# A change to a kernel

A Trainium2 kernel in Tile for eight cores. Each change is traced through the code before it is run; then its result is given, and at the end why.

## The inputs

From the reference program:

~~~python
D_MODEL = 1024
BATCH = 1
SEQ = 512
DEPTH = 1
GRID_W = 64
CTX_LEN = 256
EPS = 1e-6
MLA_HEADS = 8
MLA_NOPE = 64
MLA_ROPE = 32
MLA_V_HEAD = 64
MLA_Q_LORA = 384
MLA_KV_LORA = 256
MLA_WIDTH = MLA_HEADS * MLA_V_HEAD
MLA_SCALE = (MLA_NOPE + MLA_ROPE) ** -0.5
ROPE_AXIS_DIM = MLA_ROPE // 2
ROPE_THETA = 10000.0
Q_BLOCK = 128
GLA_HEADS = 4
GLA_HEAD_K = 128
GLA_HEAD_V = 128
GLA_KEY = GLA_HEADS * GLA_HEAD_K
GLA_VALUE = GLA_HEADS * GLA_HEAD_V
GLA_QSCALE = GLA_HEAD_K ** -0.5
GATE_RANK = 16
GATE_NORM = 16.0
GLA_CHUNK = 64
D_FF = 2816
CONV_W = 3
IN_SPLITS = (MLA_Q_LORA, MLA_KV_LORA, MLA_ROPE, GLA_KEY, GLA_KEY, GLA_VALUE, GLA_VALUE, 2 * GATE_RANK, 2 * D_MODEL)
IN_COLS = sum(IN_SPLITS)
kernel_name = "hybrid_mla_gla_convglu_dit"
~~~

## The kernel

This version passes the check below. Parts that the changes do not touch are left out, as marked.

~~~python
import numpy as np
import ml_dtypes
from concourse import mybir
import concourse.bass as bass
BF = mybir.dt.bfloat16
F32 = mybir.dt.float32
FR = mybir.dt.float32r
ACT = mybir.ActivationFunctionType
ALU = mybir.AluOpType
AX = mybir.AxisListType
# ... lines 11 to 17 stand in the diff
    return {}
def _bf(a):
    return np.asarray(a, dtype=np.float32).astype(ml_dtypes.bfloat16)
def _consts():
    ident = np.eye(128, dtype=np.float32)
    blk = np.kron(np.eye(2), np.ones((64, 64)))
    per_dir = []
    s = np.arange(128)
    for d in range(2):
# ... lines 27 to 33 stand in the diff
        par = np.zeros((128, 2))
        par[:, d] = 1
        per_dir.append(np.concatenate([L / 16, U / 16, L, swap, tot / 16, par], axis=1))
    cdir = _bf(np.stack(per_dir))
    t = np.arange(512)
    row, col = (t // 64).astype(np.float64), (t % 64).astype(np.float64)
    inv = 10000.0 ** (-np.arange(0, 16, 2) / 16.0)
    ar, ac = row[:, None] * inv, col[:, None] * inv
    ang = np.concatenate([ar, ar, ac, ac], axis=1)
    tq = np.concatenate([np.cos(ang).T, np.sin(ang).T], axis=0)
    tk = np.zeros((8, 64, 96))
    for r in range(8):
        tk[r, :, :64] = tq[:, 64 * r:64 * r + 64]
        tk[r, :32, 64:] = 1.0
    return _bf(ident), cdir, tq.astype(np.float32), tk.astype(np.float32)
def kernel(tc, ins, outs):
    nc = tc.nc
    out = outs[0]
    V, S, P, T, SY = nc.vector, nc.scalar, nc.gpsimd, nc.tensor, nc.sync
    ident_np, cdir_np, tq_np, tk_np = _consts()
    ident_d = nc.inline_tensor(ident_np, name="c_ident")
    cdir_d = nc.inline_tensor(cdir_np, name="c_dir")
    tq_d = nc.inline_tensor(tq_np, name="c_tq")
    tk_d = nc.inline_tensor(tk_np, name="c_tk")
    ET = mybir.EngineType
    regs = [ET.SP, ET.Activation, ET.DVE]
    pid = nc.partition_id(engines=regs)
    dr = nc.snap(pid % 2, engines=regs)
    gh = nc.snap(pid // 2, engines=[ET.SP, ET.Activation])
    x, ctx = ins["x"][0], ins["ctx"][0]
    w_in, w_ada = ins["w_in"][0], ins["w_ada"][0]
    from contextlib import ExitStack
    with ExitStack() as es:
        sb = es.enter_context(tc.sbuf_pool(name="sb", bufs=1))
        wk = es.enter_context(tc.sbuf_pool(name="wk", bufs=2))
        ps = es.enter_context(tc.psum_pool(name="ps", bufs=1))
        def mm(name, shape=(128, 512), dt=F32):
            return ps.tile(list(shape), dt, name=name, tag="mm", bufs=4)
        def acc(name, shape=(128, 512), dt=F32):
            return ps.tile(list(shape), dt, name=name, tag="acc", bufs=2)
        def wide(name, shape=(128, 1024), dt=F32):
            return ps.tile(list(shape), dt, name=name, tag="wide", bufs=1)
        early = tc.sbuf_pool(name="early", bufs=1)
        pools = {"cur": early.__enter__()}
        def T_(shape, name, dt=BF):
            keep = name in PERSIST or pools["cur"] is None
            return (sb if keep else pools["cur"]).tile(list(shape), dt, name=name, tag=ALIAS.get(name, name))
        SYNC = mybir.DependencyInfo(mybir.DependencyClass.Sync, mybir.DependencyReason.DATA)
        def after(inst, name):
            tc.add_manual_dep(inst.ins, name, SYNC, reason="queue order")
        chain = []
        def ld(dst, src, depth=0, eng=None):
            i = (eng or SY).dma_start(out=dst, in_=src)
            if depth and len(chain) >= depth:
                after(i, chain[-depth].ins.name)
            chain.append(i)
# ... lines 90 to 109 stand in the diff
        vof = {}
        for nm, n in vec_src:
            a = ins[nm]
            a = a if len(a.shape) == 1 else a[0]
# ... lines 114 to 166 stand in the diff
        for t, nm, nk in ((wbg, "w_br_gla", 4), (wbm, "w_br_mla", 4), (wo, "w_out", 8)):
# ... lines 168 to 175 stand in the diff
        epst = sb.tile([128, 1], F32, name="epst")
        V.memset(epst[:], EPS)
        def rsqrt(dst, src, n=128):
# ... lines 179 to 189 stand in the diff
                for k in range(8):
                    T.matmul(pm[:, b, :], w[:, k, b * 128:(b + 1) * 128], sc[:, :, k], start=(k == 0), stop=False)
                T.matmul(pm[:, b, :], brow[:, boff + b * 128:boff + (b + 1) * 128], ones[0:1, 0:2], start=False, stop=True)
            return pm
        def bcast(dst, src, pattern, kind):
            with tc.collective(replica_groups=G8, shared_outs=[dst], sems=1) as cc:
                (rs,) = cc.sems
                inc = cc.remote_dma_broadcast_einops(dst, src, remote_sem=rs, **{kind: pattern})
                cc.wait_inc(rs, inc, acquire=[dst])
        pm1 = mod_part("a", wa1, 2, 0)
        ms1 = T_([128, 4], "ms1", F32)
# ... lines 201 to 206 stand in the diff
        V.tensor_copy(vec[:], pv[:])
# ... lines 208 to 425 stand in the diff
        u1 = T_([128, 512], "u1", F32)
        u2 = T_([128, 512], "u2", F32)
# ... lines 428 to 445 stand in the diff
        for j in range(6):
            pst = mm(f"pst{j}")
            T.matmul(pst[:], ka[:, j * 128:(j + 1) * 128], qa[:], start=True, stop=True)
            S.activation(pt_[:, j, :], pst[:], ACT.Exp, scale=float(96 ** -0.5))
            T.matmul(poo[:], vp[:, j, :], pt_[:, j, :], start=(j == 0), stop=(j == 5))
            T.matmul(psm[:], ones[:], pt_[:, j, :], start=(j == 0), stop=(j == 5))
        rc = T_([128, 512], "rc", F32)
        S.activation(rc[:], psm[:], ACT.Ln)
        S.activation(rc[:], rc[:], ACT.Exp, scale=-1.0)
        mls = T_([128, 8, 64], "mls")
# ... lines 456 to 474 stand in the diff
        for m in range(3):
            n = msz[m]
            pcw = mm(f"pcw{m}", (128, 10), BF)
            T.transpose(pcw[0:n, :], cw[:, m * 128:m * 128 + n], ident[0:10, 0:10])
            V.tensor_copy(cwT[0:n, m, :], pcw[0:n, :])
            for t in range(9):
                P.tensor_scalar(dg[0:n, m, t, :], ident[0:n, :], cwT[0:n, m, t:t + 1], None, ALU.mult)
        gp = T_([128, 3, 10, 66], "gp")
        P.memset(gp[:], 0.0)
        pm2 = mod_part("b", wa2, 4, 256)
        ms2 = T_([128, 4], "ms2", F32)
        V.tensor_copy(ms2[:], pm2[:, :, 0])
        mod2 = T_([128, 8, 4], "mod2", F32)
        bcast(mod2[:], ms2[:], "R p f -> S p R f", "repeat")
        m2 = mod2[:].rearrange("p r b -> p (r b)")
        gt1, sh2, sc2, gt2 = (m2[:, i * 8:(i + 1) * 8] for i in range(4))
        g2 = T_([128, 8], "g2", F32)
# ... lines 492 to 528 stand in the diff
        sqo = T_([128, 256], "sqo")
        S.activation(sqo[:], og[:], ACT.Square, scale=128 ** -0.5)
        pso = mm("pso", (128, 256))
# ... lines 532 to 538 stand in the diff
        for b in range(8):
            for k in range(4):
                T.matmul(pbg[:, b * 64:(b + 1) * 64], wbg[:, k, b * 128:(b + 1) * 128], yg[:, k * 64:(k + 1) * 64], start=(k == 0), stop=(k == 3))
        om = T_([128, 256], "om")
        mrv = mlr[:].rearrange("p (h d) f -> p h d f", d=2)
        V.tensor_tensor(om[:].rearrange("p (h f) -> p h f", h=4), mrv[:, :, 0, :], mrv[:, :, 1, :], ALU.add)
        pbm = mm("pbm")
        for b in range(8):
            for k in range(4):
                T.matmul(pbm[:, b * 64:(b + 1) * 64], wbm[:, k, b * 128:(b + 1) * 128], om[:, k * 64:(k + 1) * 64], start=(k == 0), stop=(k == 3))
# ... lines 549 to 563 stand in the diff
        def rms(xin, name):
            s_ = T_([128, 512], f"s_{name}")
            S.activation(s_[:], xin[:], ACT.Square, scale=1.0 / 32.0)
            p_ = mm(f"p_{name}", (128, 64))
            for b in range(8):
                T.matmul(p_[:], ones[:], s_[:, b * 64:(b + 1) * 64], start=(b == 0), stop=(b == 7))
            r_ = T_([128, 64], f"r_{name}", F32)
            rsqrt(r_[:], p_[:])
            return r_[:].unsqueeze(1).to_broadcast([128, 8, 64])
        r2 = rms(x1, "n2")
        h2f = T_([128, 512], "h2f", F32)
        h2 = T_([128, 512], "h2")
        V.tensor_tensor(v3(h2f), v3(x1), r2, ALU.mult)
        V.tensor_tensor(v3(h2f), v3(h2f), bc(g2[:]), ALU.mult)
        V.tensor_tensor(v3(h2), v3(h2f), bc(sh2), ALU.add)
        h2g = T_([128, 8, 8, 64], "h2g")
        bcast(h2g[:].rearrange("p r b f -> p r (b f)"), h2[:], "R p f -> S p R f", "repeat")
        gl = T_([128, 3, 512], "gl")
        ac = T_([128, 3, 512], "ac")
        for m in range(3):
            n = msz[m]
            pgt = mm(f"pgt{m}")
            for k in range(8):
                T.matmul(pgt[0:n, :], wug[:, k, m * 128:m * 128 + n], h2g[:, :, k, :], start=(k == 0), stop=(k == 7))
            S.copy(gp[0:n, m, 1:9, 1:65], pgt[0:n, :].rearrange("p (r f) -> p r f", f=64))
        for m in range(3):
            n = msz[m]
            pvl = mm(f"pvl{m}")
            for k in range(8):
                T.matmul(pvl[0:n, :], wuv[:, k, m * 128:m * 128 + n], h2g[:, :, k, :], start=(k == 0), stop=(k == 7))
            pcv = acc(f"pcv{m}")
# ... lines 595 to 597 left out
            S.activation(gl[0:n, m, :], pcv[0:n, :], ACT.Gelu, bias=cwT[0:n, m, 9:10])
            V.tensor_tensor(ac[0:n, m, :], pvl[0:n, :], gl[0:n, m, :], ALU.mult)
        pf = acc("pf")
        for h in range(2):
            dn = T_([128, 8, 4, 64], f"dn{h}")
            drr = T_([128, 8, 256], f"drr{h}")
            for bb in range(4):
                b = 4 * h + bb
                pdn = mm(f"pdn{b}")
                for m in range(3):
                    n = msz[m]
                    T.matmul(pdn[:], wd[0:n, m, b * 128:(b + 1) * 128], ac[0:n, m, :], start=(m == 0), stop=(m == 2))
                eng = S.copy if b % 2 else V.tensor_copy
                eng(dn[:, :, bb, :], pdn[:].rearrange("p (s f) -> p s f", f=64))
            bcast(drr[:], dn[:].rearrange("p s b f -> p s (b f)"), "R p S f -> S p R f", "rearrange")
            for r in range(8):
                T.matmul(pf[:, h * 256:(h + 1) * 256], ident[:], drr[:, r, :], start=(r == 0), stop=(r == 7))
        x2 = T_([128, 512], "x2", F32)
        V.tensor_tensor(v3(x2), v3(pf), bc(gt2), ALU.mult)
        V.tensor_tensor(x2[:], x2[:], x1[:], ALU.add)
        r3 = rms(x2, "n3")
        y = T_([128, 512], "y")
        V.tensor_tensor(v3(x2), v3(x2), r3, ALU.mult)
        V.tensor_tensor(v3(y), v3(x2), bc(vcol("final_g")), ALU.mult)
        pfo = mm("pfo", (64, 1024), BF)
        for b in range(8):
            T.transpose(pfo[:, b * 128:(b + 1) * 128], y[:, b * 64:(b + 1) * 64], ident[:])
        os_ = T_([64, 1024], "os_")
        V.tensor_copy(os_[:, 0:512], pfo[:, 0:512])
        S.copy(os_[:, 512:1024], pfo[:, 512:1024])
        oall = T_([64, 8, 1024], "oall")
        bcast(oall[:], os_[:], "R p f -> S p R f", "repeat")
        for q in range(4):
            (SY if q % 2 else S).dma_start(out=out[0, q * 128:(q + 1) * 128, :].rearrange("(r p) f -> p r f", p=64), in_=oall[:, 2 * q:2 * q + 2, :])
~~~

## The check

Each version is built for the chip and then run in the instruction-level simulator with its race detector on. The run must end, and the outputs must be finite and agree with the reference within bounds. A version can fail by a data race, a semaphore race, a deadlock, NaN or inf, wrong values, a read of memory that it has not written, or a refusal by the build. The simulator fills memory that was never written with NaN and refuses most reads of bytes that still belong to an earlier tile. Tile gives a tile its slot at its first write; tiles of one tag take their slots in the order in which the code first writes them, while other ready work may be reordered; a deadlock over slots is found when the kernel is built.

## Change 1, to the kernel above

~~~diff
--- before.py
+++ after.py
@@ -11,7 +11,7 @@
 G8 = [list(range(8))]
 EPS = 1e-6
 PERSIST = set(
-    "ident cdir vrow xo wgr wgt wbm wbg wo cw cwT ones sc brow wa2 vec hown gr_ mlr".split()
+    "ident vrow xo wbm wbg wo cw cwT ones sc brow wa2 vec gr_ mlr gtr wug wuv wd xT".split()
 )
 ALIAS = {"u1": "eb", "u2": "en"}
 def input_shard_spec():
@@ -27,7 +27,7 @@
         lower = (s[:, None] <= s[None, :]) if d == 0 else (s[:, None] >= s[None, :])
         L = lower * blk
         U = blk - L
-        swap = ident if d == 0 else np.roll(ident, 64, axis=1)
+        swap = ident
         tot = np.zeros((128, 2))
         tot[:64, 0] = 1
         tot[64:, 1] = 1
@@ -90,20 +90,18 @@
             return i
         wada_v = w_ada.rearrange("(p k) c -> p k c", k=8)
         win_v = w_in.rearrange("(k p) c -> p k c", p=128)
-        wlr = T_([128, 8, 768], "wlr")
-        xall = T_([128, 6, 1024], "xall")
-        wa1 = T_([128, 8, 256], "wa1")
         cvec = T_([128, 2, 8], "cvec")
         ld(cvec[:, 0, :], ins["c"][0].rearrange("(p k) -> p k", k=8))
         ld(cvec[:, 1, :], ins["c_ctx"].rearrange("(p k) -> p k", k=8))
+        wa1 = T_([128, 8, 256], "wa1")
+        brow = T_([1, 768], "brow")
         ld(wa1[:], wada_v[:, :, bass.ds(pid * 256, 256)], eng=S)
-        brow = T_([1, 768], "brow")
         ld(brow[:, 0:256], ins["b_ada"][:, bass.ds(pid * 256, 256)], eng=S)
+        xo = T_([96, 1024], "xo")
+        ld(xo[0:64, :], x[bass.ds(pid * 64, 64), :])
+        ld(xo[64:96, :], ctx[bass.ds(pid * 32, 32), :])
         ident = T_([128, 128], "ident")
-        ld(ident[:], ident_d[:, :])
-        xo = T_([96, 1024], "xo")
-        ld(xo[0:64, :], x[bass.ds(pid * 64, 64), :], eng=S)
-        ld(xo[64:96, :], ctx[bass.ds(pid * 32, 32), :], eng=S)
+        ld(ident[:], ident_d[:, :], eng=S)
         vrow = T_([30, 128], "vrow")
         vec_src = [("norm1_g", 8), ("q_norm_g", 3), ("kv_norm_g", 2), ("norm2_g", 8), ("final_g", 8), ("gla_norm_g", 1)]
         o = 0
@@ -114,53 +112,49 @@
             ld(vrow[o:o + n, :], a.rearrange("(k p) -> k p", p=128))
             vof[nm] = (o, n)
             o += n
+        wlr = T_([128, 8, 768], "wlr")
+        xall = T_([128, 6, 1024], "xall")
+        xt = [xall[:, j, :] for j in range(6)]
+        DEP = 2
+        del chain[:]
         ld(wlr[:, :, 384:640], win_v[:, :, 384:640])
         ld(wlr[:, :, 704:736], win_v[:, :, 640:672])
+        ld(wlr[:, :, 0:384], win_v[:, :, 0:384], DEP)
+        tk = T_([128, 96], "tk", F32)
+        ld(tk[64:128, :], tk_d[bass.ds(pid, 1), :, :].rearrange("a p c -> (a p) c"), DEP)
+        ld(xall[:, 4:6, :], ctx.rearrange("(j p) f -> p j f", p=128), DEP)
+        ld(xall[:, 0:2, :], x[0:256, :].rearrange("(j p) f -> p j f", p=128), DEP)
+        ld(xall[:, 2:4, :], x[256:512, :].rearrange("(j p) f -> p j f", p=128), DEP)
+        wkv = T_([128, 8, 256], "wkv")
+        wgl = T_([128, 8, 16], "wgl")
+        wq = T_([128, 8, 128], "wq")
+        ld(wgl[:], win_v[:, :, bass.ds(dr * 16 + 2720, 16)], DEP)
+        ld(wkv[:, :, 0:128], win_v[:, :, bass.ds(gh * 128 + 1184, 128)], DEP)
+        ld(wq[:], win_v[:, :, bass.ds(gh * 128 + 672, 128)], DEP)
+        wdec = T_([17, 128], "wdec")
+        ld(wdec[0:16, :], ins["gla_w_decay"][0][bass.ds(dr, 1), :, bass.ds(gh * 128, 128)].rearrange("a r c -> (a r) c"), DEP)
+        ld(wdec[16:17, :], ins["gla_b_decay"][0][bass.ds(dr, 1), bass.ds(gh * 128, 128)], DEP)
         cdir = T_([128, 516], "cdir")
-        ld(cdir[:], cdir_d[bass.ds(dr, 1), :, :].rearrange("a p c -> p (a c)"))
-        Lc, Uc, Mk, Sw = (cdir[:, i * 128:(i + 1) * 128] for i in range(4))
+        ld(cdir[:], cdir_d[bass.ds(dr, 1), :, :].rearrange("a p c -> p (a c)"), DEP)
+        Lc, Uc, Mk = (cdir[:, i * 128:(i + 1) * 128] for i in range(3))
         tot, par = cdir[:, 512:514], cdir[:, 514:516]
-        tk = T_([128, 96], "tk", F32)
-        ld(tk[64:128, :], tk_d[bass.ds(pid, 1), :, :].rearrange("a p c -> (a p) c"))
-        ld(wlr[:, :, 0:384], win_v[:, :, 0:384])
-        xt = [xall[:, j, :] for j in range(6)]
-        for j in (4, 5, 0, 1, 2, 3):
-            n = 4 if j < 4 else 2
-            jj = j if j < 4 else j - 4
-            src = x if j < 4 else ctx
-            ld(xt[j], src[bass.ds(dr * ((n - 1 - 2 * jj) * 128) + jj * 128, 128), :])
-        wkv = T_([128, 8, 272], "wkv")
-        wq = T_([128, 8, 128], "wq")
-        ld(wkv[:, :, 0:128], win_v[:, :, bass.ds(gh * 128 + 1184, 128)])
-        ld(wkv[:, :, 128:256], win_v[:, :, bass.ds(gh * 128 + 1696, 128)])
-        ld(wkv[:, :, 256:272], win_v[:, :, bass.ds(dr * 16 + 2720, 16)])
-        wdec = T_([17, 128], "wdec")
-        ld(wdec[0:16, :], ins["gla_w_decay"][0][bass.ds(dr, 1), :, bass.ds(gh * 128, 128)].rearrange("a r c -> (a r) c"))
-        ld(wdec[16:17, :], ins["gla_b_decay"][0][bass.ds(dr, 1), bass.ds(gh * 128, 128)])
-        ld(wq[:], win_v[:, :, bass.ds(gh * 128 + 672, 128)])
+        ld(wkv[:, :, 128:256], win_v[:, :, bass.ds(gh * 128 + 1696, 128)], DEP)
         wuq = T_([128, 3, 128], "wuq")
-        ld(wuq[:, :, 0:96], ins["w_uq"][0].rearrange("(k p) c -> p k c", p=128)[:, :, bass.ds(pid * 96, 96)])
+        ld(wuq[:, :, 0:96], ins["w_uq"][0].rearrange("(k p) c -> p k c", p=128)[:, :, bass.ds(pid * 96, 96)], DEP)
         wuk = T_([128, 2, 128], "wuk")
-        ld(wuk[:], ins["w_ukv"][0].rearrange("(k p) c -> p k c", p=128)[:, :, bass.ds(pid * 128, 128)])
+        ld(wuk[:], ins["w_ukv"][0].rearrange("(k p) c -> p k c", p=128)[:, :, bass.ds(pid * 128, 128)], DEP)
         tq = T_([128, 512], "tq", F32)
-        ld(tq[64:128, :], tq_d[:, :])
+        ld(tq[64:128, :], tq_d[:, :], DEP)
+        wgt = T_([128, 3, 8, 128], "wgt")
+        for g, c0 in enumerate((pid * 128 + 2752, pid * 128 + 3776, gh * 128 + 2208)):
+            ld(wgt[:, g, :, :], win_v[:, :, bass.ds(c0, 128)], DEP)
         cw = T_([10, 352], "cw")
-        ld(cw[0:9, :], ins["conv_w"][0].rearrange("a b c -> (a b) c")[:, bass.ds(pid * 352, 352)])
-        ld(cw[9:10, :], ins["conv_b"][:, bass.ds(pid * 352, 352)])
-        DEP = 3
-        ld(brow[:, 256:768], ins["b_ada"][:, bass.ds(pid * 512 + 2048, 512)])
+        ld(cw[0:9, :], ins["conv_w"][0].rearrange("a b c -> (a b) c")[:, bass.ds(pid * 352, 352)], DEP)
+        ld(cw[9:10, :], ins["conv_b"][:, bass.ds(pid * 352, 352)], DEP)
+        ld(brow[:, 256:768], ins["b_ada"][:, bass.ds(pid * 512 + 2048, 512)], DEP)
         wa2 = T_([128, 8, 512], "wa2")
         for q in range(2):
             ld(wa2[:, q * 4:q * 4 + 4, :], wada_v[:, q * 4:q * 4 + 4, bass.ds(pid * 512 + 2048, 512)], DEP)
-        wgs = []
-        def load_gate(q):
-            t = sb.tile([128, 8, 512], BF, name=f"wg{q}", tag="wg", bufs=3)
-            c0 = 2208 if q == 0 else 2240 + q * 512
-            for h in range(2):
-                ld(t[:, h * 4:h * 4 + 4, :], win_v[:, h * 4:h * 4 + 4, c0:c0 + 512], DEP)
-            wgs.append(t)
-        for q in range(3):
-            load_gate(q)
         wbg = T_([128, 4, 1024], "wbg")
         wbm = T_([128, 4, 1024], "wbm")
         wo = T_([128, 8, 1024], "wo")
@@ -168,8 +162,16 @@
             v = ins[nm][0].rearrange("(k p) c -> p k c", p=128)
             for q in range(0, nk, 2):
                 ld(t[:, q:q + 2, :], v[:, q:q + 2, :], DEP)
-        identf = T_([128, 128], "identf", F32)
-        V.tensor_copy(identf[:], ident[:])
+        wup_v = ins["w_up"][0].rearrange("(k p) c -> p k c", p=128)
+        wug = T_([128, 8, 352], "wug")
+        wuv = T_([128, 8, 352], "wuv")
+        for t, c0 in ((wug, 2816), (wuv, 0)):
+            for q in range(2):
+                ld(t[:, q * 4:q * 4 + 4, :], wup_v[:, q * 4:q * 4 + 4, bass.ds(pid * 352 + c0, 352)], DEP)
+        wd = T_([128, 3, 1024], "wd")
+        wdn = ins["w_down"][0]
+        ld(wd[:, 0:2, :], wdn[bass.ds(pid * 352, 256), :].rearrange("(k p) c -> p k c", p=128), DEP)
+        ld(wd[0:96, 2, :], wdn[bass.ds(pid * 352 + 256, 96), :], DEP)
         S.preload_act_table_set("natural_log_exp_and_others")
         ones = T_([128, 128], "ones")
         V.memset(ones[:], 1.0)
@@ -179,11 +181,13 @@
             S.activation(dst, src, ACT.Ln, bias=epst[0:n, :])
             S.activation(dst, dst, ACT.Exp, scale=-0.5)
         e = T_([128, 16], "silu_e", F32)
-        S.activation(e[:], cvec[:].rearrange("p c k -> p (c k)"), ACT.Exp, scale=-1.0)
+        cv = cvec[:].rearrange("p c k -> p (c k)")
+        V.tensor_scalar(e[:], cv, -80.0, None, ALU.max)
+        S.activation(e[:], e[:], ACT.Exp, scale=-1.0)
         V.tensor_scalar(e[:], e[:], 1.0, None, ALU.add)
         V.reciprocal(e[:], e[:])
         sc = T_([128, 2, 8], "sc")
-        V.tensor_tensor(sc[:].rearrange("p c k -> p (c k)"), cvec[:].rearrange("p c k -> p (c k)"), e[:], ALU.mult)
+        V.tensor_tensor(sc[:].rearrange("p c k -> p (c k)"), cv, e[:], ALU.mult)
         def mod_part(name, w, nblk, boff):
             pm = mm(f"pm_{name}", (128, nblk, 2))
             for b in range(nblk):
@@ -201,6 +205,17 @@
         V.tensor_copy(ms1[:], pm1[:].rearrange("p b c -> p (b c)"))
         mod1 = T_([128, 8, 4], "mod1", F32)
         bcast(mod1[:], ms1[:], "R p f -> S p R f", "repeat")
+        junko = wk.tile([96, 1024], BF, name="junko", tag="junk", bufs=2)
+        sso = T_([96, 2], "sso", F32)
+        S.activation(junko[:], xo[:], ACT.Square, scale=1.0 / 32.0, accum_out=sso[:, 0:1])
+        rsqrt(sso[:, 1:2], sso[:, 0:1], 96)
+        identf = T_([128, 128], "identf", F32)
+        V.tensor_copy(identf[:], ident[:])
+        xno = T_([96, 1024], "xno", F32)
+        V.tensor_scalar(xno[:], xo[:], sso[:, 1:2], None, ALU.mult)
+        pho = wide("pho", (128, 8, 128))
+        for k in range(8):
+            T.transpose(pho[:, k, 0:96], xno[:, k * 128:(k + 1) * 128], identf[0:96, 0:96])
         pv = mm("pv", (128, 30), BF)
         T.transpose(pv[:], vrow[:], ident[0:30, 0:30])
         vec = T_([128, 30], "vec", F32)
@@ -208,218 +223,166 @@
         def vcol(nm):
             o, n = vof[nm]
             return vec[:, o:o + n]
+        P.memset(wlr[:, :, 640:704], 0.0)
+        kr = wlr[:, :, 704:736].rearrange("p k (a h e) -> p k a h e", a=2, h=2)
+        ro = wlr[:, :, 736:768].rearrange("p k (a h e) -> p k a h e", a=2, h=2)
+        for a in range(2):
+            P.tensor_scalar(ro[:, :, a, 0, :], kr[:, :, a, 1, :], -1.0, None, ALU.mult)
+            P.tensor_copy(ro[:, :, a, 1, :], kr[:, :, a, 0, :])
+        pxo = mm("pxo", (128, 512), BF)
+        for k in range(8):
+            T.transpose(pxo[:, k * 64:(k + 1) * 64], xo[0:64, k * 128:(k + 1) * 128], ident[0:64, 0:64])
+        xT = T_([128, 512], "xT")
+        S.copy(xT[:], pxo[:])
         m1v = mod1[:].rearrange("p r (b c) -> p (r b) c", c=2)
         g1 = T_([128, 2, 8], "g1", F32)
         sh1 = T_([128, 2, 8], "sh1", F32)
         for c in range(2):
             V.scalar_tensor_tensor(g1[:, c, :], m1v[:, 8:16, c], 1.0, vcol("norm1_g"), ALU.add, ALU.mult)
             V.tensor_copy(sh1[:, c, :], m1v[:, 0:8, c])
-        ssq = T_([128, 6], "ssq", F32)
-        rs = T_([128, 6], "rs", F32)
-        xn = {}
-        for j in (4, 5, 0, 1, 2, 3):
-            junk = wk.tile([128, 1024], BF, name="junk", tag="junk", bufs=2)
-            if j % 2:
-                V.scalar_tensor_tensor(junk[:], xt[j], 1.0 / 1024.0, xt[j], ALU.mult, ALU.mult, accum_out=ssq[:, j:j + 1])
-            else:
-                S.activation(junk[:], xt[j], ACT.Square, scale=1.0 / 32.0, accum_out=ssq[:, j:j + 1])
-            rsqrt(rs[:, j:j + 1], ssq[:, j:j + 1])
-            t = xall[:, j, :]
-            V.tensor_scalar(t, xt[j], rs[:, j:j + 1], None, ALU.mult)
-            xn[j] = t
-        hl = T_([128, 8, 512], "hl")
-        hc = T_([128, 8, 256], "hc")
-        for k in range(8):
-            pl = mm(f"pl{k}")
-            for j in range(4):
-                T.matmul(pl[:, j * 128:(j + 1) * 128], xn[j][:, k * 128:(k + 1) * 128], Sw, start=True, stop=True)
-            V.tensor_scalar(hl[:, k, :], pl[:], g1[:, 0, k:k + 1], sh1[:, 0, k:k + 1], ALU.mult, ALU.add)
-            pc = mm(f"pc{k}", (128, 256))
-            for j in range(2):
-                T.matmul(pc[:, j * 128:(j + 1) * 128], xn[4 + j][:, k * 128:(k + 1) * 128], Sw, start=True, stop=True)
-            S.activation(hc[:, k, :], pc[:], ACT.Identity, scale=g1[:, 1, k:k + 1], bias=sh1[:, 1, k:k + 1])
         hown = T_([128, 8, 96], "hown")
-        junko = wk.tile([96, 1024], BF, name="junko", tag="junk", bufs=2)
-        sso = T_([96, 2], "sso", F32)
-        S.activation(junko[:], xo[:], ACT.Square, scale=1.0 / 32.0, accum_out=sso[:, 0:1])
-        rsqrt(sso[:, 1:2], sso[:, 0:1], 96)
-        xno = T_([96, 1024], "xno", F32)
-        V.tensor_scalar(xno[:], xo[:], sso[:, 1:2], None, ALU.mult)
-        pho = wide("pho", (128, 8, 128))
-        for k in range(8):
-            T.transpose(pho[:, k, 0:96], xno[:, k * 128:(k + 1) * 128], identf[0:96, 0:96])
         hof = T_([128, 8, 96], "hof", F32)
+        hlo = T_([128, 8, 96], "hlo")
         for c, (n0, n) in enumerate(((0, 64), (64, 32))):
             V.tensor_tensor(hof[:, :, n0:n0 + n], pho[:, :, n0:n0 + n], g1[:, c, :].unsqueeze(2).to_broadcast([128, 8, n]), ALU.mult)
             V.tensor_tensor(hof[:, :, n0:n0 + n], hof[:, :, n0:n0 + n], sh1[:, c, :].unsqueeze(2).to_broadcast([128, 8, n]), ALU.add)
-        hlo = T_([128, 8, 96], "hlo")
         S.copy(hown[:], hof[:])
         V.tensor_tensor(hlo[:], hof[:], hown[:], ALU.subtract)
-        P.memset(wlr[:, :, 640:704], 0.0)
-        kr = wlr[:, :, 704:736].rearrange("p k (a h e) -> p k a h e", a=2, h=2)
-        ro = wlr[:, :, 736:768].rearrange("p k (a h e) -> p k a h e", a=2, h=2)
-        for a in range(2):
-            V.tensor_scalar(ro[:, :, a, 0, :], kr[:, :, a, 1, :], -1.0, None, ALU.mult)
-            V.tensor_copy(ro[:, :, a, 1, :], kr[:, :, a, 0, :])
+        ssq = T_([128, 6], "ssq", F32)
+        rs = T_([128, 6], "rs", F32)
+        def xstat(j0):
+            for j in (j0, j0 + 1):
+                junk = wk.tile([128, 1024], BF, name="junk", tag="junk", bufs=2)
+                if j % 2:
+                    V.scalar_tensor_tensor(junk[:], xt[j], 1.0 / 1024.0, xt[j], ALU.mult, ALU.mult, accum_out=ssq[:, j:j + 1])
+                else:
+                    S.activation(junk[:], xt[j], ACT.Square, scale=1.0 / 32.0, accum_out=ssq[:, j:j + 1])
+            rsqrt(rs[:, j0:j0 + 2], ssq[:, j0:j0 + 2])
+            for j in (j0, j0 + 1):
+                V.tensor_scalar(xt[j], xt[j], rs[:, j:j + 1], None, ALU.mult)
+        xstat(4)
         plr = mm("plr", (128, 480))
-        for b in range(6):
+        for b in (3, 4, 5, 0, 1, 2):
             n = 64 if b < 3 else 96
             of = b * 64 if b < 3 else 192 + (b - 3) * 96
             for k in range(8):
                 T.matmul(plr[:, of:of + n], wlr[:, k, b * 128:(b + 1) * 128], hown[:, k, 0:n], start=(k == 0), stop=False)
                 T.matmul(plr[:, of:of + n], wlr[:, k, b * 128:(b + 1) * 128], hlo[:, k, 0:n], start=False, stop=(k == 7))
         sq = T_([128, 384], "sq")
+        S.activation(sq[:, 192:384], plr[:, 192:384], ACT.Square, scale=1.0 / 16.0)
         S.activation(sq[:, 0:192], plr[:, 0:192], ACT.Square, scale=384 ** -0.5)
-        S.activation(sq[:, 192:384], plr[:, 192:384], ACT.Square, scale=1.0 / 16.0)
         pss = mm("pss", (128, 160))
+        for b in range(2):
+            T.matmul(pss[:, 64:160], ones[:], sq[:, 192 + b * 96:288 + b * 96], start=(b == 0), stop=(b == 1))
         for b in range(3):
             T.matmul(pss[:, 0:64], ones[:], sq[:, b * 64:(b + 1) * 64], start=(b == 0), stop=(b == 2))
-        for b in range(2):
-            T.matmul(pss[:, 64:160], ones[:], sq[:, 192 + b * 96:288 + b * 96], start=(b == 0), stop=(b == 1))
         rlr = T_([128, 160], "rlr", F32)
         rsqrt(rlr[:], pss[:])
         qs = T_([128, 3, 64], "qs")
         kvs = T_([128, 3, 96], "kvs")
         P.memset(kvs[:, 2, :], 0.0)
-        for b in range(2):
-            V.scalar_tensor_tensor(kvs[:, b, :], plr[:, 192 + b * 96:288 + b * 96], vcol("kv_norm_g")[:, b:b + 1], rlr[:, 64:160], ALU.mult, ALU.mult)
         t1 = T_([128, 96], "t1", F32)
         t2 = T_([128, 96], "t2", F32)
         V.tensor_tensor(t1[64:96, :], plr[64:96, 384:480], tk[64:96, :], ALU.mult)
         V.tensor_tensor(t2[64:96, :], plr[96:128, 384:480], tk[96:128, :], ALU.mult)
         V.tensor_tensor(kvs[64:96, 2, :], t1[64:96, :], t2[64:96, :], ALU.add)
+        for b in range(2):
+            V.scalar_tensor_tensor(kvs[:, b, :], plr[:, 192 + b * 96:288 + b * 96], vcol("kv_norm_g")[:, b:b + 1], rlr[:, 64:160], ALU.mult, ALU.mult)
         for b in range(3):
             V.scalar_tensor_tensor(qs[:, b, :], plr[:, b * 64:b * 64 + 64], vcol("q_norm_g")[:, b:b + 1], rlr[:, 0:64], ALU.mult, ALU.mult)
         kvg = T_([128, 3, 8, 96], "kvg")
         bcast(kvg[:], kvs[:], "R p b f -> S p b R f", "repeat")
         qg = T_([128, 3, 8, 64], "qg")
         bcast(qg[:], qs[:], "R p b f -> S p b R f", "repeat")
+        xstat(0)
+        xstat(2)
+        hl = T_([128, 8, 512], "hl")
+        hc = T_([128, 8, 256], "hc")
+        pq = acc("pq")
+        pkT = acc("pkT")
+        pgl = wide("pgl", (16, 1024))
+        pls = {}
+        def h_trans(k):
+            pl = mm(f"pl{k}", (128, 512), BF)
+            pc = mm(f"pc{k}", (128, 256), BF)
+            for j in range(4):
+                T.transpose(pl[:, j * 128:(j + 1) * 128], xt[j][:, k * 128:(k + 1) * 128], ident[:])
+            for j in range(2):
+                T.transpose(pc[:, j * 128:(j + 1) * 128], xt[4 + j][:, k * 128:(k + 1) * 128], ident[:])
+            pls[k] = (pl, pc)
+        def h_mod(k):
+            pl, pc = pls[k]
+            for c, (dst, src) in enumerate(((hl[:, k, :], pl[:]), (hc[:, k, :], pc[:]))):
+                if (k + c) % 2 == 0:
+                    V.tensor_scalar(dst, src, g1[:, c, k:k + 1], sh1[:, c, k:k + 1], ALU.mult, ALU.add)
+                else:
+                    S.activation(dst, src, ACT.Identity, scale=g1[:, c, k:k + 1], bias=sh1[:, c, k:k + 1])
+        h_trans(0)
+        for k in range(8):
+            h_mod(k)
+            if k < 7:
+                h_trans(k + 1)
+            f = dict(start=(k == 0), stop=(k == 7))
+            T.matmul(pgl[:, 0:512], wgl[:, k, :], hl[:, k, :], **f)
+            T.matmul(pgl[:, 512:768], wgl[:, k, :], hc[:, k, :], **f)
+            T.matmul(pq[:], wq[:, k, :], hl[:, k, :], **f)
+            T.matmul(pkT[:], wkv[:, k, 0:128], hl[:, k, :], **f)
+        glT = T_([32, 768], "glT")
+        P.memset(glT[:], 1.0)
+        S.copy(glT[0:16, 512:768], pgl[:, 512:768])
+        V.tensor_copy(glT[0:16, 0:512], pgl[:, 0:512])
+        lsg = T_([128, 6, 128], "lsg")
+        ab = T_([128, 6, 128], "ab", F32)
+        vk = T_([128, 6, 256], "vk")
         def htile(j, k):
             return hl[:, k, j * 128:(j + 1) * 128] if j < 4 else hc[:, k, (j - 4) * 128:(j - 3) * 128]
-        order = [4, 5, 0, 1, 2, 3]
-        vk = T_([128, 6, 256], "vk")
-        v2 = T_([128, 6, 256], "v2")
-        P.memset(v2[:], 0.0)
-        glo = T_([128, 6, 16], "glo")
-        glT = T_([32, 768], "glT")
-        V.memset(glT[:], 1.0)
-        lsg = T_([128, 6, 128], "lsg")
-        ab = T_([128, 6, 128], "ab", F32)
-        ab2 = T_([128, 6, 128], "ab2", F32)
-        for j in order:
-            pk = mm(f"pk{j}", (128, 272))
-            for k in range(8):
-                T.matmul(pk[:], htile(j, k), wkv[:, k, :], start=(k == 0), stop=(k == 7))
-            S.copy(glo[:, j, :], pk[:, 256:272])
-            S.copy(vk[:, j, 0:128], pk[:, 0:128])
-            S.copy(vk[:, j, 128:256], pk[:, 128:256])
-            V.tensor_copy(v2[0:64, j, 0:128], pk[0:64, 128:256])
-            V.tensor_copy(v2[64:128, j, 128:256], pk[64:128, 128:256])
-            pt = mm(f"pt{j}", (16, 128), BF)
-            T.transpose(pt[:], glo[:, j, :], ident[:])
-            V.tensor_copy(glT[0:16, j * 128:(j + 1) * 128], pt[:])
-            pg = mm(f"pg{j}", (128, 128))
-            T.matmul(pg[:], glT[0:17, j * 128:(j + 1) * 128], wdec[:], start=True, stop=True)
-            V.tensor_scalar(ab[:, j, :], pg[:], 0.0, None, ALU.min)
-            V.scalar_tensor_tensor(ab2[:, j, :], ab[:, j, :], 2.0, pg[:], ALU.mult, ALU.subtract)
-            S.activation(ab2[:, j, :], ab2[:, j, :], ACT.Exp)
-            S.activation(ab2[:, j, :], ab2[:, j, :], ACT.Ln, bias=1.0)
-            V.tensor_tensor(lsg[:, j, :], ab[:, j, :], ab2[:, j, :], ALU.subtract)
-        vb = T_([128, 4, 128], "vb")
-        kd = T_([128, 6, 128], "kd")
-        dk = T_([128, 6, 128], "dk", F32)
-        dec = T_([128, 12], "dec", F32)
-        pdc = mm("pdc", (128, 12))
-        for j in order:
-            if j < 4:
-                S.copy(vb[:, j, :], vk[:, j, 128:256])
-            pu = mm(f"pu{j}", (128, 128))
-            T.matmul(pu[:], Uc, lsg[:, j, :], start=True, stop=True)
-            S.activation(dk[:, j, :], pu[:], ACT.Exp)
-            V.tensor_tensor(kd[:, j, :], vk[:, j, 0:128], dk[:, j, :], ALU.mult)
-            T.matmul(pdc[:, 2 * j:2 * j + 2], lsg[:, j, :], tot, start=True, stop=True)
-        S.activation(dec[:], pdc[:], ACT.Exp)
+        def decay_pair(j0):
+            pg = mm(f"pg{j0}", (128, 2, 128))
+            for i in range(2):
+                T.matmul(pg[:, i, :], glT[0:17, (j0 + i) * 128:(j0 + i + 1) * 128], wdec[:], start=True, stop=True)
+            a = ab[:, j0:j0 + 2, :]
+            S.activation(a, pg[:], ACT.Abs)
+            S.activation(a, a, ACT.Exp, scale=-1.0)
+            S.activation(a, a, ACT.Ln, bias=1.0)
+            V.scalar_tensor_tensor(lsg[:, j0:j0 + 2, :], pg[:], 0.0, a, ALU.min, ALU.subtract)
+        def kv_pair(j0):
+            pk = mm(f"pk{j0}", (128, 2, 256))
+            for i in range(2):
+                for k in range(8):
+                    T.matmul(pk[:, i, :], htile(j0 + i, k), wkv[:, k, :], start=(k == 0), stop=(k == 7))
+            V.tensor_copy(vk[:, j0:j0 + 2, :], pk[:])
+        for j0 in (4, 0, 2):
+            decay_pair(j0)
         pb = mm("pb")
         for j in range(4):
             T.matmul(pb[:, j * 128:(j + 1) * 128], lsg[:, j, :], Lc, start=True, stop=True)
         lnq = T_([128, 1], "lnq", F32)
-        V.memset(lnq[:], float(np.log(128.0 ** -0.5)))
+        P.memset(lnq[:], float(np.log(128.0 ** -0.5)))
         eb = T_([128, 512], "eb", F32)
         en = T_([128, 512], "en", F32)
         S.activation(eb[:], pb[:], ACT.Exp, bias=lnq[:])
         S.activation(en[:], pb[:], ACT.Exp, scale=-1.0)
-        qe = T_([128, 512], "qe")
-        ke = T_([128, 512], "ke")
-        pq = mm("pq")
-        for k in range(8):
-            T.matmul(pq[:], wq[:, k, :], hl[:, k, :], start=(k == 0), stop=(k == 7))
+        qe = T_([128, 512], "qe", FR)
+        ke = T_([128, 512], "ke", FR)
         V.tensor_tensor(qe[:], pq[:], eb[:], ALU.mult)
-        pkT = mm("pkT")
-        for k in range(8):
-            T.matmul(pkT[:], wkv[:, k, 0:128], hl[:, k, :], start=(k == 0), stop=(k == 7))
         V.tensor_tensor(ke[:], pkT[:], en[:], ALU.mult)
-        st = T_([128, 128], "st", F32)
-        sin = T_([128, 8, 128], "sin")
-        first = True
-        for j in order:
-            puu = mm(f"puu{j}", (128, 256))
-            T.matmul(puu[:], kd[:, j, :], v2[:, j, :], start=True, stop=True)
-            for c in range(2):
-                ch = 2 * j + c
-                if j < 4:
-                    S.copy(sin[:, ch, :], st[:])
-                if ch == 7:
-                    continue
-                if first:
-                    V.tensor_copy(st[:], puu[:, c * 128:(c + 1) * 128])
-                    first = False
-                else:
-                    V.scalar_tensor_tensor(st[:], st[:], dec[:, ch:ch + 1], puu[:, c * 128:(c + 1) * 128], ALU.mult, ALU.add)
-        at = T_([128, 4, 128], "at")
-        gs = T_([128, 8, 64], "gs")
-        po = acc("po")
-        for j in range(4):
-            pa = mm(f"pa{j}", (128, 128))
-            sl = slice(j * 128, (j + 1) * 128)
-            T.matmul(pa[:], ke[:, sl], qe[:, sl], start=True, stop=True)
-            V.tensor_tensor(at[:, j, :], pa[:], Mk, ALU.mult)
-            T.matmul(po[:, sl], vb[:, j, :], at[:, j, :], start=True, stop=False)
-            for c in range(2):
-                s2 = slice(j * 128 + c * 64, j * 128 + c * 64 + 64)
-                T.matmul(po[:, s2], sin[:, 2 * j + c, :], qe[:, s2], start=False, stop=(c == 1))
-        for i in range(8):
-            V.tensor_copy(gs[:, bass.ds(dr * (7 - 2 * i) + i, 1), :].rearrange("p a f -> p (a f)"), po[:, i * 64:(i + 1) * 64])
-        gr_ = T_([128, 8, 64], "gr_")
-        bcast(gr_[:], gs[:], "R p S f -> S p R f", "rearrange")
         wr = wuq[:, :, 64:96].rearrange("p k (a h e) -> p k a h e", a=2, h=2)
         wt = wuq[:, :, 96:128].rearrange("p k (a h e) -> p k a h e", a=2, h=2)
         for a in range(2):
-            V.tensor_scalar(wt[:, :, a, 0, :], wr[:, :, a, 1, :], -1.0, None, ALU.mult)
-            V.tensor_copy(wt[:, :, a, 1, :], wr[:, :, a, 0, :])
+            P.tensor_scalar(wt[:, :, a, 0, :], wr[:, :, a, 1, :], -1.0, None, ALU.mult)
+            P.tensor_copy(wt[:, :, a, 1, :], wr[:, :, a, 0, :])
         wvp = T_([128, 2, 128], "wvp")
         parf = T_([128, 2], "parf", F32)
-        V.tensor_copy(parf[:], par)
+        P.tensor_copy(parf[:], par)
         for k in range(2):
             for a in range(2):
-                V.tensor_scalar(wvp[:, k, a * 64:(a + 1) * 64], wuk[:, k, 64:128], parf[:, a:a + 1], None, ALU.mult)
+                P.tensor_scalar(wvp[:, k, a * 64:(a + 1) * 64], wuk[:, k, 64:128], parf[:, a:a + 1], None, ALU.mult)
         ka = T_([97, 768], "ka", FR)
         qa = T_([97, 512], "qa", FR)
-        V.memset(ka[96:97, :].bitcast(F32), 1.0)
+        P.memset(ka[96:97, :].bitcast(F32), 1.0)
         kvf = kvg[:].rearrange("p b r f -> p b (r f)")
-        for n0, n in ((0, 512), (512, 256)):
-            pkn = mm(f"pkn{n0}", (64, n))
-            for k in range(2):
-                T.matmul(pkn[:], wuk[:, k, 0:64], kvf[:, k, n0:n0 + n], start=(k == 0), stop=(k == 1))
-            S.copy(ka[0:64, n0:n0 + n], pkn[:])
-        V.tensor_copy(ka[64:96, :], kvf[64:96, 2, :])
-        vp = T_([128, 6, 128], "vp")
-        for j in range(6):
-            pvv = mm(f"pvv{j}", (128, 128))
-            for k in range(2):
-                T.matmul(pvv[:], kvf[:, k, j * 128:(j + 1) * 128], wvp[:, k, :], start=(k == 0), stop=(k == 1))
-            S.copy(vp[:, j, :], pvv[:])
+        qf = qg[:].rearrange("p b r f -> p b (r f)")
         pqq = mm("pqq")
-        qf = qg[:].rearrange("p b r f -> p b (r f)")
         for k in range(3):
             T.matmul(pqq[:], wuq[:, k, :], qf[:, k, :], start=(k == 0), stop=(k == 2))
         S.copy(qa[0:64, :], pqq[0:64, :])
@@ -428,18 +391,71 @@
         V.tensor_tensor(u1[64:96, :], pqq[64:96, :], tq[64:96, :], ALU.mult)
         V.tensor_tensor(u2[64:96, :], pqq[96:128, :], tq[96:128, :], ALU.mult)
         V.tensor_tensor(qa[64:96, :], u1[64:96, :], u2[64:96, :], ALU.add)
+        for n0, n in ((0, 512), (512, 256)):
+            pkn = mm(f"pkn{n0}", (64, n))
+            for k in range(2):
+                T.matmul(pkn[:], wuk[:, k, 0:64], kvf[:, k, n0:n0 + n], start=(k == 0), stop=(k == 1))
+            S.copy(ka[0:64, n0:n0 + n], pkn[:])
+        V.tensor_copy(ka[64:96, :], kvf[64:96, 2, :])
+        kv_pair(4)
         nm = T_([128, 4, 128], "nm")
         P.memset(nm[:], 0.0)
         nmf = T_([128, 4], "nmf", F32)
         pmr = acc("pmr")
-        for j in range(4):
+        def row_max(j):
             pw = wide(f"pw{j}", (128, 768))
             for n0, n in ((0, 512), (512, 256)):
                 T.matmul(pw[:, n0:n0 + n], qa[0:96, j * 128:(j + 1) * 128], ka[0:96, n0:n0 + n], start=True, stop=True)
             V.reduce_max(nmf[:, j:j + 1], pw[:], axis=AX.X)
             V.tensor_scalar(nm[:, j, 96:97], nmf[:, j:j + 1], -1.0, None, ALU.mult)
             T.matmul(pmr[:, j * 128:(j + 1) * 128], nm[:, j, :], ident[:], start=True, stop=True)
+        row_max(0)
+        kv_pair(0)
+        dk = T_([128, 6, 128], "dk", F32)
+        dec = T_([128, 12], "dec", F32)
+        kd = T_([128, 6, 128], "kd")
+        for j0, n in ((4, 2), (0, 4)):
+            pu = mm(f"pu{j0}", (128, n, 128))
+            for i in range(n):
+                T.matmul(pu[:, i, :], Uc, lsg[:, j0 + i, :], start=True, stop=True)
+            S.activation(dk[:, j0:j0 + n, :], pu[:], ACT.Exp)
+        pdc = mm("pdc", (128, 12))
+        for j in range(6):
+            T.matmul(pdc[:, 2 * j:2 * j + 2], lsg[:, j, :], tot, start=True, stop=True)
+        S.activation(dec[:], pdc[:], ACT.Exp)
+        row_max(1)
+        kv_pair(2)
+        V.tensor_tensor(kd[:], vk[:, :, 0:128], dk[:], ALU.mult)
+        row_max(2)
+        row_max(3)
         V.tensor_copy(qa[96:97, :], pmr[96:97, :])
+        vp = T_([128, 6, 128], "vp")
+        for j0 in (0, 3):
+            pvv = mm(f"pvv{j0}", (128, 3, 128))
+            for i in range(3):
+                for k in range(2):
+                    T.matmul(pvv[:, i, :], kvf[:, k, (j0 + i) * 128:(j0 + i + 1) * 128], wvp[:, k, :], start=(k == 0), stop=(k == 1))
+            S.copy(vp[:, j0:j0 + 3, :], pvv[:])
+        puc = mm("puc", (128, 4, 128))
+        pul = wide("pul", (128, 8, 128))
+        for ch in range(12):
+            j, h = ch // 2, slice((ch % 2) * 64, (ch % 2) * 64 + 64)
+            dst = pul[:, ch, :] if ch < 8 else puc[:, ch - 8, :]
+            T.matmul(dst, kd[h, j, :], vk[h, j, 128:256], start=True, stop=True)
+        sth = T_([128, 8, 128], "sth", FR)
+        st = T_([128, 2, 128], "st", F32)
+        def dyn(i, n):
+            return dr * (n - 1 - 2 * i) + i
+        V.tensor_copy(st[:, 0, :], puc[:, bass.ds(dyn(0, 4), 1), :].rearrange("p a f -> p (a f)"))
+        prev = st[:, 0, :]
+        for i in range(1, 4):
+            nxt = st[:, i % 2, :] if i < 3 else sth[:, bass.ds(dyn(0, 8), 1), :].rearrange("p a f -> p (a f)")
+            V.scalar_tensor_tensor(nxt, prev, dec[:, bass.ds(dyn(i, 4) + 8, 1)], puc[:, bass.ds(dyn(i, 4), 1), :].rearrange("p a f -> p (a f)"), ALU.mult, ALU.add)
+            prev = nxt
+        for i in range(7):
+            nxt = sth[:, bass.ds(dyn(i + 1, 8), 1), :].rearrange("p a f -> p (a f)")
+            V.scalar_tensor_tensor(nxt, prev, dec[:, bass.ds(dyn(i, 8), 1)], pul[:, bass.ds(dyn(i, 8), 1), :].rearrange("p a f -> p (a f)"), ALU.mult, ALU.add)
+            prev = nxt
         pt_ = T_([128, 6, 512], "pt_")
         poo = acc("poo")
         psm = acc("psm")
@@ -456,19 +472,42 @@
         V.tensor_tensor(mls[:].rearrange("p s f -> p (s f)"), poo[:], rc[:], ALU.mult)
         mlr = T_([128, 8, 64], "mlr")
         bcast(mlr[:], mls[:], "R p S f -> S p R f", "rearrange")
+        at = T_([128, 4, 128], "at")
+        gs = T_([128, 8, 64], "gs")
+        po = wide("po", (128, 512))
+        for j in range(4):
+            pa = mm(f"pa{j}", (128, 128))
+            sl = slice(j * 128, (j + 1) * 128)
+            T.matmul(pa[:], ke[:, sl], qe[:, sl], start=True, stop=True)
+            V.tensor_tensor(at[:, j, :], pa[:], Mk, ALU.mult)
+            T.matmul(po[:, sl], vk[:, j, 128:256], at[:, j, :], start=True, stop=False)
+            for c in range(2):
+                s2 = slice(j * 128 + c * 64, j * 128 + c * 64 + 64)
+                T.matmul(po[:, s2], sth[:, 2 * j + c, :], qe[:, s2], start=False, stop=(c == 1))
+        V.tensor_copy(gs[:].rearrange("p s f -> p (s f)"), po[:])
+        gr_ = T_([128, 8, 64], "gr_")
+        bcast(gr_[:], gs[:], "R p S f -> S p R f", "rearrange")
+        gts = T_([128, 8, 3, 64], "gts")
+        gm = T_([128, 2, 512], "gm", F32)
+        for g in (2, 0, 1):
+            pgt_ = mm(f"pgt_{g}")
+            for k in range(8):
+                T.matmul(pgt_[:], wgt[:, g, k, :], hl[:, k, :], start=(k == 0), stop=(k == 7))
+            m = gm[:, g % 2, :]
+            V.tensor_scalar(m, pgt_[:], -80.0, None, ALU.max)
+            S.activation(m, m, ACT.Exp, scale=-1.0)
+            S.activation(m, m, ACT.Ln, bias=1.0)
+            dst = gts[:, :, g, :]
+            if g < 2:
+                S.activation(dst, m.rearrange("p (s f) -> p s f", f=64), ACT.Exp, scale=-1.0)
+            else:
+                S.activation(m, m, ACT.Exp, scale=-1.0)
+                V.scalar_tensor_tensor(dst, pgt_[:].rearrange("p (s f) -> p s f", f=64), vcol("gla_norm_g"), m.rearrange("p (s f) -> p s f", f=64), ALU.mult, ALU.mult)
+        gtr = T_([128, 8, 3, 64], "gtr")
+        bcast(gtr[:].rearrange("p r g f -> p r (g f)"), gts[:].rearrange("p s g f -> p s (g f)"), "R p S f -> S p R f", "rearrange")
         early.__exit__(None, None, None)
         late = es.enter_context(tc.sbuf_pool(name="late", bufs=1, reuse_waits="tile"))
         pools["cur"] = late
-        wup_v = ins["w_up"][0].rearrange("(k p) c -> p k c", p=128)
-        wug = T_([128, 8, 352], "wug")
-        wuv = T_([128, 8, 352], "wuv")
-        for t, c0 in ((wug, 2816), (wuv, 0)):
-            for q in range(2):
-                ld(t[:, q * 4:q * 4 + 4, :], wup_v[:, q * 4:q * 4 + 4, bass.ds(pid * 352 + c0, 352)], DEP)
-        wd = T_([128, 3, 1024], "wd")
-        wdn = ins["w_down"][0]
-        ld(wd[:, 0:2, :], wdn[bass.ds(pid * 352, 256), :].rearrange("(k p) c -> p k c", p=128), DEP)
-        ld(wd[0:96, 2, :], wdn[bass.ds(pid * 352 + 256, 96), :], DEP)
         cwT = T_([128, 3, 10], "cwT", F32)
         dg = T_([128, 3, 9, 128], "dg")
         msz = [128, 128, 96]
@@ -492,37 +531,8 @@
         V.scalar_tensor_tensor(g2[:], sc2, 1.0, vcol("norm2_g"), ALU.add, ALU.mult)
         def bc(ap):
             return ap.unsqueeze(2).to_broadcast([128, 8, 64])
-        def sigmoid(dst, src, n):
-            m = late.tile([128, n], F32, name=f"sgm{n}", tag="sgm", bufs=2)
-            V.tensor_scalar(m[:], src, 0.0, None, ALU.min)
-            V.scalar_tensor_tensor(dst, m[:], 2.0, src, ALU.mult, ALU.subtract)
-            S.activation(dst, dst, ACT.Exp)
-            S.activation(dst, dst, ACT.Ln, bias=1.0)
-            V.tensor_tensor(dst, m[:], dst, ALU.subtract)
-            S.activation(dst, dst, ACT.Exp)
-        sgr = T_([128, 256], "sgr", F32)
-        pgr = mm("pgr", (128, 256))
-        for b in range(4):
-            for k in range(8):
-                T.matmul(pgr[:, b * 64:(b + 1) * 64], wgs[0][:, k, b * 128:(b + 1) * 128], hown[:, k, 0:64], start=(k == 0), stop=(k == 7))
-        sigmoid(sgr[:], pgr[:], 256)
-        V.tensor_tensor(sgr[:], sgr[:], pgr[:], ALU.mult)
-        V.tensor_scalar(sgr[:], sgr[:], vcol("gla_norm_g"), None, ALU.mult)
-        sg = T_([128, 2, 512], "sg", F32)
-        load_gate(3)
-        load_gate(4)
-        for h in range(2):
-            pgg = mm(f"pgg{h}")
-            for b in range(8):
-                for k in range(8):
-                    c0 = (b % 4) * 128
-                    T.matmul(pgg[:, b * 64:(b + 1) * 64], wgs[1 + h * 2 + b // 4][:, k, c0:c0 + 128], hown[:, k, 0:64], start=(k == 0), stop=(k == 7))
-            sigmoid(sg[:, h, :], pgg[:], 512)
-        pxo = mm("pxo", (128, 512), BF)
-        for k in range(8):
-            T.transpose(pxo[:, k * 64:(k + 1) * 64], xo[0:64, k * 128:(k + 1) * 128], ident[0:64, 0:64])
-        xT = T_([128, 512], "xT")
-        V.tensor_copy(xT[:], pxo[:])
+        def v3(t):
+            return t[:].rearrange("p (b f) -> p b f", f=64)
         og = T_([128, 256], "og", F32)
         grv = gr_[:].rearrange("p (h d) f -> p h d f", d=2)
         V.tensor_tensor(og[:].rearrange("p (h f) -> p h f", h=4), grv[:, :, 0, :], grv[:, :, 1, :], ALU.add)
@@ -532,7 +542,7 @@
         T.matmul(pso[:], ones[:], sqo[:], start=True, stop=True)
         ro_ = T_([128, 256], "ro_", F32)
         rsqrt(ro_[:], pso[:])
-        V.tensor_tensor(og[:], og[:], sgr[:], ALU.mult)
+        V.tensor_tensor(og[:].rearrange("p (h f) -> p h f", h=4), og[:].rearrange("p (h f) -> p h f", h=4), gtr[:, 0:8:2, 2, :], ALU.mult)
         yg = T_([128, 256], "yg")
         V.tensor_tensor(yg[:], og[:], ro_[:], ALU.mult)
         pbg = mm("pbg")
@@ -549,15 +559,13 @@
         mg = T_([128, 512], "mg", F32)
         mg2 = T_([128, 512], "mg2", F32)
         mgb = T_([128, 512], "mgb")
-        V.tensor_tensor(mg2[:], pbg[:], sg[:, 1, :], ALU.mult)
-        V.tensor_tensor(mg[:], pbm[:], sg[:, 0, :], ALU.mult)
+        V.tensor_tensor(v3(mg2), v3(pbg), gtr[:, :, 1, :], ALU.mult)
+        V.tensor_tensor(v3(mg), v3(pbm), gtr[:, :, 0, :], ALU.mult)
         V.tensor_tensor(mgb[:], mg[:], mg2[:], ALU.add)
         pmx = mm("pmx")
         for b in range(8):
             for k in range(8):
                 T.matmul(pmx[:, b * 64:(b + 1) * 64], wo[:, k, b * 128:(b + 1) * 128], mgb[:, k * 64:(k + 1) * 64], start=(k == 0), stop=(k == 7))
-        def v3(t):
-            return t[:].rearrange("p (b f) -> p b f", f=64)
         x1 = T_([128, 512], "x1", F32)
         V.tensor_tensor(v3(x1), v3(pmx), bc(gt1), ALU.mult)
         V.tensor_tensor(x1[:], x1[:], xT[:], ALU.add)
~~~

### Trace

1. The diff in order.
- PERSIST drops `cdir`, `hown`, `wgr` and adds `gtr wug wuv wd xT`. `swap` becomes `ident`.
- Loads are reordered with `DEP = 2` after `del chain[:]`. `xall` now comes in natural order; `wkv` shrinks to 256 columns; `wgl` and `wgt` are new; `wug/wuv/wd` load early.
- The silu clamps at -80.
- The own-token block, `pxo/xT` and the `ro` writes (now on `P`) move up.
- `xstat`, `h_trans` and `h_mod` are new. `pq`, `pkT` take tag `acc` and `pgl` takes `wide`.
- `decay_pair` and `kv_pair` work in pairs. `qe`, `ke` and `sth` are float32r. `row_max` is interleaved.
- `puc` (`mm`) and `pul` (`wide`) hold chunk states; `v2` is gone. `st/sth` recur with `dr`-dependent indices.
- `po` moves to `wide`. Gates become `gts/gtr` with a broadcast. Late gate code is removed.

2. Names and lifetimes. After `early.__exit__`, are early tiles still read? The late code reads `gtr`, `gr_`, `mlr`, `xT`, `wug`, `wuv`, `wd`, `vec`, `ident`, `ones`, `cw`, `sc`, `brow`, `wa2`, `wbg`, `wbm`, `wo`, all listed in PERSIST, and `epst`, a tile of `sb`. `hl`, `gts` and `cdir` are last used before the exit. `hown` has no late reader now. Closed by the PERSIST string.

3. Space. `sb` loses 3 x 8192 bytes of gate buffers, `hown` 1536 and `cdir` 1032. It gains `wug`, `wuv` 5632 each, `wd` 6144, `xT` 1024, `gtr` 3072, together 21504. The early pool loses `v2`, `ab2`, `qe/ke`-sized pieces and more, against `gts` 3072, `gm` 4096, 2048 extra in `sth` and `qe/ke` doubling by 2048. No dangerous growth. PSUM: four `mm` banks, two `acc`, two for `wide`, which is eight.

4. Slots. `wide` is written in the order pho, pgl, pw0 to pw3, pul, po. `pho` ends at the `hof` multiply, `pgl` at the two `glT` copies, each `pw` at its `reduce_max`, `pul` at the `sth` chain. `acc`: pq, pkT, pmr, poo, psm, then pcv0 to pcv2 and pf. `pmr` needs `pq` released by `qe`, `poo` needs `pkT` released by `ke`, `psm` needs `pmr` released by the copy to `qa[96:97]`, which `pst0` needs as well. For `mm`, can `pl1` wait on something behind it? Four slots hold plr, pss, pl0, pc0; `pl1` needs one of them free, and the readers of `plr` and `pss` depend only on earlier work. No cycle.

5. Loads. With `DEP = 2` each load depends on the one two before it, always backwards, so the chain cannot close on itself. `wgl` reads 16 columns at `dr*16+2720`; the splits give 2720 for the ranks, 2208 for the GLA gate and 2752 for the two wide gates, which fits `wgt`. `wkv` columns 0:128 and 128:256 are both loaded.

6. Direction. Tokens are no longer reversed; is the scan still right for `dr = 1`? `dyn(i, n) = dr*(n-1-2i)+i` gives i for 0 and n-1-i for 1. Context: first chunk `dyn(0,4)`, then i=1,2 into `st`, i=3 into `sth[dyn(0,8)]`. Main: i=0 writes `dyn(1,8)`, i=3 writes `dyn(4,8)`, i=6 writes `dyn(7,8)`. With `dr = 1` these are slots 6, 3 and 0, so all eight are filled before `po`. The decay column `+8` addresses context chunks. Within a chunk, `L` already has the `s >= s` form for d=1. `gs` then needs no reordering.

7. Arithmetic. `lsg = min(x,0) - ln(1+exp(-|x|))` is log-sigmoid. The gates use exp of at most 80, finite in float32; then Ln with bias 1, then Exp of the negative, which is the sigmoid. The `g == 2` line multiplies by `pgt_` and the per-partition norm weight, as the old code did. `gtr[:, 0:8:2, 2, :]` selects ranks 0, 2, 4, 6, which are heads 0 to 3. `gm[:, 0]` is shared by g=2 and g=0, a tracked reuse.

8. Operands. New `P` instructions touch `wlr`, `wuq`, `wuk`, `wvp`, `parf`, `cdir`, `glT`, `lnq` and `ka`, all SBUF. Each VectorE instruction on PSUM has one PSUM tensor input (`pg` with `a`, `pul` with `prev`). Both operands of `ke`/`qe` and `sth`/`qe` are float32r. `dr` is snapped for DVE. The `glT` memset covers row 16 before the 17-row matmul.

9. Accumulation bits. `pk` runs k=0..7 for i=0 to its end before i=1 opens. `plr` and `pss` also finish one group before the next. `pgl` runs two interleaved groups, columns 0:512 and 512:768, in different 2 KiB banks. `pq` and `pkT` have a bank each. No open sum loses its bits.

10. The state matmuls. The old code used `kd[:, j, :]` with 128 rows against the zero-filled `v2`. The new lines are `h = slice((ch % 2) * 64, (ch % 2) * 64 + 64)` and `T.matmul(dst, kd[h, j, :], vk[h, j, 128:256], start=True, stop=True)`. At ch=0 the contraction uses partitions 0-63 and writes `pul[:, 0, :]`, bytes 0-511. At ch=1 it uses partitions 64-127 and writes `pul[:, 1, :]`, bytes 512-1023, the same bank. A middle trip, ch=4 and 5, writes bytes 2048-3071, both in the second bank. The last, ch=10 and 11, writes `puc` slots 2 and 3, one bank. All outputs span 128 partitions, so every quadrant is shared.

11. Does anything order ch=0 before ch=1? Their row groups are disjoint, so the array may run them together. The Trainium skill's PSUM page says that different row tiles may not access one PSUM bank at the same time, that software must synchronise them, and that such writes raise the collision error. Tile gives two TensorE instructions on one tile queue order only, which it names as insufficient across row tiles. The skill's TensorE page has matmuls start and end in program order, but with starts about 4 ns apart for distinct row groups, so their writes overlap. No wait stands between the two: `kd` and `vk` are complete before ch=0, and no other engine touches `pul` between them. The pair remains unordered.

12. Elsewhere the same pattern is absent: in `mod_part` the one-row bias matmul shares row 0 with the 128-row ones; the `po` operands use all 128 rows; `pg` always uses rows 0-16; `pxo` always rows 0-63.

13. Weighing. Slots, lifetimes, scan order and gate algebra close. What stays open is the alternating row halves writing into one bank of `pul` and of `puc`, six adjacent pairs on every core and schedule. Values would otherwise match, so the forecast is a PSUM bank conflict reported as a data race; the doubt is whether the detector follows row tiles within TensorE.

Verdict before the run: it fails with a data race (chance of passing: 35 in 100).

### Result

The version failed with a data race.

~~~text
concourse.bass_interp.WorkerRaceCondition: Worker process crashed during simulation: 1 (exit code 1), 2 (exit code 1), 3 (exit code 1), 4 (exit code 1), 5 (exit code 1), 6 (exit code 1), 7 (exit code 1), 8 (exit code 1)
Worker 1 raised bass_rust.PsumBankConflict: PSUM bank conflict (core 0): PE WRITE(puc_771) and the earlier PE WRITE(puc_771) both use PSUM bank 0, partitions 0-31, and nothing orders them: the earlier instruction is PE instruction #616 and engine PE is only synchronized with PE instructions through #588. PSUM collision: two Tensor Engine matmuls from different row tiles (stationary operands at SBUF partitions 0 and 64, tiling mode 64x128) write the same PSUM bank quadrant (partitions 0-127 and 0-127) without ordering. The PE array runs different row tiles of one tiling mode concurrently; on tr [cut]
Prior Instruction I-781 :  PE Matmult wait:S[Activation_88]>=45 out=[dt.float32@puc_771_set:[[512, 128], [1, 128]]] in=[dt.bfloat16@vk_579_set+1152:[[1536, 64], [1, 128]], dt.bfloat16@kd_697_set+512:[[768, 64], [1, 128]]] start_tensor_calc=True stop_tensor_calc=True tile_size=(64, 128) tile_position=(0, 0) ldweights=False  layer=timed_kernel
Current Instruction I-782 :  PE Matmult out=[dt.float32@puc_771_set+128:[[512, 128], [1, 128]]] in=[dt.bfloat16@vk_579_set+99456:[[1536, 64], [1, 128]], dt.bfloat16@kd_697_set+49664:[[768, 64], [1, 128]]] start_tensor_calc=True stop_tensor_calc=True tile_size=(64, 128) tile_position=(64, 0) ldweights=False  layer=timed_kernel
Prior Instruction Traceback:
File "kernel.py", line 444, in kernel
T.matmul(dst, kd[h, j, :], vk[h, j, 128:256], start=True, stop=True)
~~~

## Why change 1 failed

Another version passed the same check. Against the failing version:

~~~diff
--- before.py
+++ after.py
@@ -409,6 +409,10 @@
             V.reduce_max(nmf[:, j:j + 1], pw[:], axis=AX.X)
             V.tensor_scalar(nm[:, j, 96:97], nmf[:, j:j + 1], -1.0, None, ALU.mult)
             T.matmul(pmr[:, j * 128:(j + 1) * 128], nm[:, j, :], ident[:], start=True, stop=True)
+        v2 = T_([128, 2, 2, 128], "v2")
+        P.memset(v2[:], 0.0)
+        for c in range(2):
+            P.tensor_copy(v2[c * 64:c * 64 + 64, :, c, :], vk[c * 64:c * 64 + 64, 4:6, 128:256])
         row_max(0)
         kv_pair(0)
         dk = T_([128, 6, 128], "dk", F32)
@@ -438,14 +442,19 @@
             S.copy(vp[:, j0:j0 + 3, :], pvv[:])
         puc = mm("puc", (128, 4, 128))
         pul = wide("pul", (128, 8, 128))
-        for ch in range(12):
-            j, h = ch // 2, slice((ch % 2) * 64, (ch % 2) * 64 + 64)
-            dst = pul[:, ch, :] if ch < 8 else puc[:, ch - 8, :]
-            T.matmul(dst, kd[h, j, :], vk[h, j, 128:256], start=True, stop=True)
+        for i in range(2):
+            T.matmul(puc[:, 2 * i:2 * i + 2, :], kd[:, 4 + i, :], v2[:, i, :, :], start=True, stop=True)
+        for c in range(2):
+            h = slice(c * 64, c * 64 + 64)
+            for j in range(4):
+                T.matmul(pul[:, c * 4 + j, :], kd[h, j, :], vk[h, j, 128:256], start=True, stop=True)
         sth = T_([128, 8, 128], "sth", FR)
         st = T_([128, 2, 128], "st", F32)
         def dyn(i, n):
             return dr * (n - 1 - 2 * i) + i
+        def dynb(i):
+            p0, p1 = ((ch % 2) * 4 + ch // 2 for ch in (i, 7 - i))
+            return dr * (p1 - p0) + p0
         V.tensor_copy(st[:, 0, :], puc[:, bass.ds(dyn(0, 4), 1), :].rearrange("p a f -> p (a f)"))
         prev = st[:, 0, :]
         for i in range(1, 4):
@@ -454,7 +463,7 @@
             prev = nxt
         for i in range(7):
             nxt = sth[:, bass.ds(dyn(i + 1, 8), 1), :].rearrange("p a f -> p (a f)")
-            V.scalar_tensor_tensor(nxt, prev, dec[:, bass.ds(dyn(i, 8), 1)], pul[:, bass.ds(dyn(i, 8), 1), :].rearrange("p a f -> p (a f)"), ALU.mult, ALU.add)
+            V.scalar_tensor_tensor(nxt, prev, dec[:, bass.ds(dyn(i, 8), 1)], pul[:, bass.ds(dynb(i), 1), :].rearrange("p a f -> p (a f)"), ALU.mult, ALU.add)
             prev = nxt
         pt_ = T_([128, 6, 512], "pt_")
         poo = acc("poo")
~~~

The fault is the row-split state matmuls: `j, h = ch // 2, slice((ch % 2) * 64, (ch % 2) * 64 + 64)` with `T.matmul(dst, kd[h, j, :], vk[h, j, 128:256], start=True, stop=True)`. The named pair is ch=8 and ch=9. I-781 reads `kd` at +512 (j=4) from partition 0 and writes `puc` at element 0. I-782 reads it from partition 64 and writes `puc` at +128. Both write one 2 KiB bank on all 128 partitions. They are different row tiles (0,0) and (64,0) of size 64x128. Nothing orders them: PE is synchronized with its own instructions only through #588, and the earlier is #616.

The deciding rule, that row tiles of one mode run concurrently and may not write the same quadrant of one bank unordered, stands in the message and on the PSUM page.

The repair cures it. `puc` contracts all 128 rows against the zero-filled `v2`. `pul[:, c * 4 + j, :]` puts rows 0-63 in slots 0-3 (bytes 0-2047) and rows 64-127 in slots 4-7, the other bank. `dynb(i)` reads chunks at their new slots. The kernel before the change was protected by full-height `kd[:, j, :]` against `v2`.

A chip would be harmed too (not run): the PSUM page gives error 1004 from 4 fp32 columns per matmul, and here there are 128.

The trace in hindsight. The forecast was right. Steps 10 and 11 decided it: alternating row halves, one bank, queue order only.

Step 1 leaves out that PERSIST also drops `wgt`. Step 3 has the `sb` pool right, 21504 gained against 27144 lost, but its count of the early pool is incomplete: the new tile `wgt`, 3 x 8 x 128 x 2 = 6144 bytes, goes there, and so do `hown` (1536) and `cdir` (1032), which leave `sb`. The build did not refuse for space.

Step 13 is false: "six adjacent pairs". Neighbours ch=1 and ch=2 also change row half inside one bank, so each of three banks has three such neighbours, nine in all.

The result settles the doubt in step 13: the detector does follow row tiles within TensorE. No second fault was named.

To carry over. When a change splits a full-height contraction into partition halves, check which PSUM bank each half writes: matmuls from different row tiles of one tiling mode that write the same quadrant need different banks, or a wait or an explicit drain between them, because queue order does not separate them.
